# A change to a kernel

A Trainium2 kernel in raw Bass. Each change is traced through the code before it is run; then its result is given, and at the end why.

## The inputs

From the reference program:

~~~python
D_MODEL = 1024
BATCH = 1
SEQ = 256
DEPTH = 1
HG_HEADS = 8
HG_KEY_DIM = 128
HG_VAL_DIM = D_MODEL // HG_HEADS
HG_KEY = HG_HEADS * HG_KEY_DIM
HG_VAL = HG_HEADS * HG_VAL_DIM
HG_CHUNK = 64
SG_GROUPS = 8
SG_GROUP_DIM = 64
SG_WIDTH = SG_GROUPS * SG_GROUP_DIM
SG_CHUNK = 128
FFN_HIDDEN = ((8 * D_MODEL // 3 + 255) // 256) * 256
PLE_DIM = 256
EPS = 1e-6
IN_SPLITS = (HG_KEY, HG_KEY, HG_KEY, HG_VAL, HG_VAL, SG_WIDTH, SG_WIDTH, D_MODEL, D_MODEL)
N_IN = HG_KEY * 3 + HG_VAL * 2 + SG_WIDTH * 2 + D_MODEL * 2
DEPTH_2 = 2
N_MIXERS = 2
FOURIER_GROUPS = 4
FOURIER_GROUP_DIM = D_MODEL // FOURIER_GROUPS
RET_HEADS = 4
RET_QK_DIM = D_MODEL // RET_HEADS
RET_V_DIM = 2 * RET_QK_DIM
RET_CHUNK = 128
ROPE_BASE = 10000.0
D_FF = -(-8 * D_MODEL // (3 * 256)) * 256
_drawn_inputs = setup_inputs
def setup_inputs(seed=0):
    out = dict(first_inputs(seed))
    for name, value in second_inputs(seed + 1).items():
        if name != "x":
            out[name + "_2"] = value
    return out
def setup_inputs(seed=0):
    import zlib
    import numpy as np
    out = dict(_drawn_inputs(seed))
    spreads = {}
    factors = {'sg_b': 2.684,
     'sg_ln_b': 5.742,
     'b_ada_2': 6.359,
     'norm_mix_g_2': 8.0,
     'norm_ffn_g_2': 8.0,
     'final_norm_g_2': 2.824,
     'b_ada_final_2': 4.281}
    for name, (base, spread) in spreads.items():
        noise = np.random.default_rng([zlib.crc32(name.encode()), seed]).standard_normal(out[name].shape)
        drawn = base * np.exp(spread * noise) if base else spread * noise
        out[name] = __import__('jax').numpy.asarray(drawn.astype(out[name].dtype))
    for name, factor in factors.items():
        out[name] = (out[name] * factor).astype(out[name].dtype)
    return out
~~~

## The kernel

This version passes the check below. Parts that the changes do not touch are left out, as marked.

~~~python
from contextlib import ExitStack
import concourse.bass as bass
from concourse import mybir
F32 = mybir.dt.float32
F32R = mybir.dt.float32r
U8 = mybir.dt.uint8
ALU = mybir.AluOpType
ACT = mybir.ActivationFunctionType
AX = mybir.AxisListType
P = 128
S = 256
TT = S // P
D = 1024
KT = D // P
FF = 2816
HALF = 130
FT = FF // P
HEADS = 8
HH = HEADS // 2
# ... lines 20 to 25 stand in the diff
WS = 4
GROUPS = FT // 2
STAGES = [("zu", 2), ("zv", 2), ("qa", 2), ("fa", 2), ("ba", 2), ("zi", 4), ("zg", 4),
          ("qb", 2), ("fb", 2), ("bb", 2), ("ga", 4), ("gb", 4), ("wb", 2), ("wa", 4),
          ("wout", 4), ("ple", 1), ("ffn0", 2 * GROUPS), ("down0", GROUPS), ("pleg", 4),
          ("fo", 4), ("ffn1", 2 * GROUPS), ("down1", GROUPS), ("rva", 4), ("rq", 4), ("rk", 4), ("rvb", 4),
          ("rg", 8), ("ro", 8), ("ffn2", 2 * GROUPS), ("down2", GROUPS)]
W0 = {}
NW = 0
for _name, _n in STAGES:
    W0[_name] = NW
# ... lines 37 to 39 left out
BANKS = 4
# ... lines 41 to 50 left out
ADA_AT = {w: a for a, w in enumerate(ADA_TICKS)}
# ... lines 52 to 54 left out
def stream_order():
    order = [("w", w) for w in range(WS)]
    for w in range(NW):
        if w + WS < NW:
            order.append(("w", w + WS))
# ... lines 60 to 63 left out
AT_RAW = {c: n for n, c in enumerate(ORDER)}
# ... lines 65 to 72 left out
    use, u = {}, 0
# ... lines 74 to 78 left out
        use[name] = u
# ... lines 80 to 107 left out
USE, JOB, RELEASE, SPLIT = plan_psum()
def tile_job(name, t, half=0):
# ... lines 110 to 116 left out
RQ = {}
NRQ = 0
for _name, _n in [("norm0", 2), ("ln", 2), ("pva", 2), ("pvb", 2), ("mix", 4), ("ffn", 2),
                  ("norm2", 2), ("norm3", 2), ("norm4", 2), ("av", 8), ("norm5", 2), ("norm6", 2)]:
    RQ[_name] = NRQ
    NRQ += _n
SS = {q: n + 1 for n, q in enumerate(RQ[name] + t for name, k in [
    ("norm0", 2), ("mix", 4), ("ffn", 2), ("norm2", 2), ("norm3", 2), ("norm4", 2), ("norm5", 2), ("norm6", 2)]
    for t in range(k))}
def program(nc, stream, x, pT, cols, rows, sg_wT, masks, ident, dft, rot, decay, out):
    with ExitStack() as ctx:
# ... lines 128 to 134 left out
        gt = [sb("gt_hi", 112, [P, FT, S], F32R), sb("gt_lo", 134, [P, FT, S], F32R)]
        xres = sb("xres", 156, [P, TT, D])
        xn = sb("xn", 164, [P, TT, D])
# ... lines 138 to 145 left out
        st = sb("st", 175.25, [P, NRQ, 3, 4])
# ... lines 147 to 182 left out
        grow = [sb("grow0", 201.25, [P, D]), sb("grow1", 197.25, [P, D])]
# ... lines 184 to 197 left out
        outb = sb("outb", 185.25, [P, TT, D])
        gfin = sb("gfin", 193.25, [P, D])
        pair = [ctx.enter_context(nc.psum_tensor(f"pair{i}", [P, 2, 512], F32)) for i in range(2)]
        tp = [ctx.enter_context(nc.psum_tensor(f"tp{i}", [P, 512], F32)) for i in range(BANKS)]
        warm = tp[BANKS - 1]
        sems = {}
        def sem(name):
            if name not in sems:
                sems[name] = ctx.enter_context(nc.semaphore(name))
            return sems[name]
# ... lines 208 to 212 left out
        w_used = sem("w_used")
# ... lines 214 to 221 left out
        ss_done = sem("ss_done")
        ms_done = sem("ms_done")
        rstd_done = sem("rstd_done")
        xn_done = sem("xn_done")
        x_ready = sem("x_ready")
# ... lines 227 to 236 left out
        out_done = sem("out_done")
        out_ready = sem("out_ready")
        fin_done = sem("fin_done")
        last_half = sem("last_half")
        consts = sem("consts")
        zg_done = sem("zg_done")
        step = sem("step")
# ... lines 244 to 273 left out
        def mixed(gr):
            return pair[(USE["fo"] + gr // 2) % 2][:, gr % 2, :]
# ... lines 276 to 282 left out
        block = ctx.enter_context(nc.Block())
        @block.sync
        def _(sp):
            sp.dma_start(xres[:, 0, :], x[:, 0, :]).then_inc(x_in[0], 16)
            sp.dma_start(idn[:], ident).then_inc(small_in, 16)
            sp.dma_start(xres[:, 1, :], x[:, 1, :]).then_inc(x_in[1], 16)
            sp.dma_start(col[:], cols).then_inc(small_in, 16)
            for q in range(PIECES):
                sp.dma_start(raw[:, 0, q * 512:(q + 1) * 512], stream[0][:, q * 512:(q + 1) * 512]).then_inc(first_in[q], 16)
            for n in range(1, RAW):
                sp.dma_start(raw[:, n, :], stream[n]).then_inc(landed[n], 16)
# ... lines 294 to 303 stand in the diff
            g.memset(ones[:], 1.0)
            g.memset(expo[:], -0.5).then_inc(consts, 1)
            pool.wait_ge(consts, 1)
            def rsqrt(q, n=1, w=1):
                for r in range(q, q + n):
                    pool.wait_ge(ms_done, r + 1)
                    g.tensor_tensor(st[:, r, 2, 0:w], st[:, r, 1, 0:w], expo[:, 0:w], ALU.pow).then_inc(rstd_done, 1)
            rsqrt(RQ["norm0"], 2)
            pool.wait_ge(hi_done, pieces_done(2))
            pool.dma_start(sgw[:], sg_wT).then_inc(sgu_in, 16)
            pool.dma_start(lnrow[:, 0, :], rows[0:1, 0:512].to_broadcast([P, 512])).then_inc(sgu_in, 16)
            pool.dma_start(lnrow[:, 1, :], rows[0:1, 512:1024].to_broadcast([P, 512])).then_inc(sgu_in, 16)
            pool.wait_ge(hi_done, pieces_done(5))
            pool.dma_start(crow[:], rows[4:5, :].to_broadcast([P, D])).then_inc(crow_in, 16)
            pool.dma_start(hgrow[:].rearrange("p a b -> p (a b)"), rows[1:2, :].to_broadcast([P, D])).then_inc(hg_in, 16)
# ... lines 319 to 323 left out
            pool.dma_start(prow[:].rearrange("p a b -> p (a b)"),
                           rows[2:4, :].rearrange("(o a) b -> o (a b)", o=1).to_broadcast([P, 2 * D])).then_inc(prow_in, 16)
            for t in range(TT):
                pool.wait_ge(tp_done, JOB["tm"] + 2 * t + 2)
                pool.dma_start(xres[:, t, :], x[:, t, :]).then_inc(x_again[t], 16)
# ... lines 329 to 332 left out
            pool.wait_ge(w_used, W0["down0"] + GROUPS)
# ... lines 334 to 342 left out
            rsqrt(RQ["norm6"], 2)
        @block.tensor
        def _(pe):
            def passes(a, b):
                return [(a[1], b[0]), (a[0], b[0]), (a[0], b[1])]
            wsp = (w_hi, w_lo)
# ... lines 349 to 353 left out
            def claim(k):
                if k >= BANKS:
                    name, value = RELEASE[k - BANKS]
                    pe.wait_ge(sem(name), value)
            def wide_part(w, use, c, t):
                for k in range(4):
                    for n, (a, b) in enumerate(passes(ht, wsp)):
                        mm = pe.matmul(pair[use % 2][:, t, :], a[:, 4 * c + k, t * P:(t + 1) * P],
                                       b[:, w % WS, k * 512:(k + 1) * 512],
                                       start=(c == 0 and k == 0 and n == 0), stop=(c == 1 and k == 3 and n == 2))
                if t == TT - 1:
                    mm.then_inc(w_used, 1)
# ... lines 366 to 374 left out
            def feat(w, use, c):
# ... lines 376 to 378 left out
                wv = [a[:, w % WS, :].rearrange("p (k n) -> p k n", k=KT) for a in wsp]
                for m in range(2):
                    for k in range(KT):
                        for n, (a, b) in enumerate(passes(wv, ht)):
                            mm = pe.matmul(pair[use % 2][:, c, m * S:(m + 1) * S], a[:, k, m * P:(m + 1) * P],
                                           b[:, k, :], start=(k == 0 and n == 0), stop=(k == KT - 1 and n == 2))
                mm.then_inc(w_used, 1)
# ... lines 386 to 399 left out
            def outer(w, n, use, src, k0=0, before={}, after={}):
                m = max(0, n - 4)
                order = [(c, t) for c in range(m) for t in range(TT)] + [(c, t) for t in range(TT) for c in range(m, n)]
                for c, t in order:
                    if (c, t) in before:
                        before[c, t]()
# ... lines 406 to 408 left out
                        claim_pair(use + t)
                    for half in range(2):
                        for k in range(2):
                            for m, (a, b) in enumerate([(1, 0), (0, 0), (0, 1)]):
                                mm = pe.matmul(pair[(use + t) % 2][:, half, :], src(a, k0 + 2 * c + k, t),
                                               wsp[b][:, (w + c) % WS, k * D + half * 512:k * D + half * 512 + 512],
                                               start=(c == 0 and k == 0 and m == 0),
                                               stop=(c == n - 1 and k == 1 and m == 2))
                    if t == TT - 1:
                        mm.then_inc(w_used, 1)
                    elif c == n - 1:
# ... lines 420 to 433 stand in the diff
                            before[c, t]()
                        if t == 0:
# ... lines 436 to 443 stand in the diff
                            after[c, t]()
                for c in range(n - 4, n):
# ... lines 446 to 462 stand in the diff
                claim(k)
                for n, a in enumerate(srcs):
                    mm = pe.transpose(tp[k % BANKS][:, n * P:(n + 1) * P], a, idn[:])
                mm.then_inc(tp_done, 1)
            def turn_tile(name, src, t, ready, n):
                def go():
                    pe.wait_ge(ready, n)
                    for half in range(2):
                        turn(tile_job(name, t) + half,
                             [src[:, t, (4 * half + k) * P:(4 * half + k + 1) * P] for k in range(4)])
# ... lines 473 to 475 left out
            def gate_rows(name, n_done, dg=dg):
                pe.wait_ge(dg_done, n_done)
                for half in range(2):
                    k = JOB[name] + half
                    claim(k)
                    for part in range(2):
                        mm = pe.matmul(tp[k % BANKS][:], ones_r[:],
                                       dg[part][:, 4 * half:4 * half + 4, :].rearrange("p a b -> p (a b)"),
                                       start=(part == 0), stop=(part == 1))
                    mm.then_inc(tp_done, 1)
# ... lines 486 to 489 left out
                turned_head(W0[name], USE[name], norm, split)
                hidden(name, jobs, 0)
                for j in range(FIRST, GROUPS):
                    wide(W0[name] + 2 * j, USE[name] + j)
                    hidden(name, jobs, j - 1)
            def down(name, jobs, after, last=False):
                before = {(0, 0): lambda: wait_split(jobs, GROUPS - 2),
                          (GROUPS - 2, 0): lambda: wait_split(jobs, GROUPS - 1),
                          (GROUPS - 1, 0): lambda: wait_split(jobs, GROUPS)}
                after = {(0, 1): lambda: hidden(name.replace("down", "ffn"), jobs, GROUPS - 1), **after}
# ... lines 500 to 506 stand in the diff
                wait_chunk(w)
                for n in range(4):
                    t, half = n // 2, n % 2
                    claim(JOB["ple"] + n)
                    for k in range(2):
                        for m, (a, b) in enumerate([(1, 0), (0, 0), (0, 1)]):
                            mm = pe.matmul(tp[(JOB["ple"] + n) % BANKS][:], pt[a][:, k, t * P:(t + 1) * P],
                                           wsp[b][:, w % WS, k * D + half * 512:k * D + half * 512 + 512],
                                           start=(k == 0 and m == 0), stop=(k == 1 and m == 2))
                    mm.then_inc(tp_done, 1)
                claim_pair(USE["ffn0"])
                pe.matmul(pair[USE["ffn0"] % 2][:, 0, 0:16], ones[:], ones[:, 0:16], start=True, stop=True).then_inc(w_used, 1)
            def levels(half, name):
                job = JOB["pa" if half == 0 else "pb"]
                for lv in range(8):
# ... lines 522 to 525 left out
                    for s in range(2):
                        k = job + 2 * lv + s
                        claim(k)
                        for hd in range(HH):
                            mm = pe.matmul(tp[k % BANKS][:, hd * P:(hd + 1) * P], sk[:, hd, s * P:(s + 1) * P],
                                           sq[:, hd, s * P:(s + 1) * P], start=True, stop=True)
                        mm.then_inc(tp_done, 1)
            def across(half):
# ... lines 534 to 536 left out
                for s in range(2):
# ... lines 538 to 540 left out
                    for hd in range(HH):
                        mm = pe.matmul(tp[k % BANKS][:, hd * P:(hd + 1) * P], ks[:, hd, s * P:(s + 1) * P],
                                       qs[:, hd, (1 - s) * P:(2 - s) * P], start=True, stop=True)
                    mm.then_inc(tp_done, 1)
            def values(half):
                pe.wait_ge(sem("p_copied"), 16 * half + 16)
                pe.wait_ge(sem("off_copied"), 2 * half + 2)
                for t in range(TT):
                    k = JOB["pva" if half == 0 else "pvb"] + t
                    claim(k)
                    for hd in range(HH):
                        for s in range(2):
                            mm = pe.matmul(tp[k % BANKS][:, hd * P:(hd + 1) * P], at[:, s, hd, t * P:(t + 1) * P],
                                           vv[:, s, (HH * half + hd) * P:(HH * half + hd + 1) * P],
                                           start=(s == 0), stop=(s == 1))
                    mm.then_inc(tp_done, 1)
# ... lines 557 to 559 left out
            def first_tile(t, half, ready, n):
                pe.wait_ge(ready, n)
                turn(tile_job("norm0", t, half), [xn[:, t, (4 * half + k) * P:(4 * half + k + 1) * P] for k in range(4)])
            def first_part(c, t, after={}):
                n = SPLIT[tile_job("norm0", t, c)] + 1
                for k in range(4):
# ... lines 566 to 578 left out
                    mm = pe.matmul(out, ht[1][:, ki, tk], w_hi[:, c, wk], start=False, stop=(c == 1 and k == 3))
                    if k in after:
                        after[k]()
                if t == TT - 1:
                    mm.then_inc(w_used, 1)
# ... lines 584 to 597 left out
            for name in ("qa", "fa", "ba"):
                for c in range(2):
                    feat(W0[name] + c, USE[name], c)
                    if name == "ba" and c == 0:
                        pe.wait_ge(ln_done, 2)
                        pe.wait_ge(sgu_in, 48)
                        for t in range(TT):
                            k = JOB["sgu"] + t
                            claim(k)
                            for gr in range(8):
                                mm = pe.matmul(tp[k % BANKS][:, gr * 64:(gr + 1) * 64], sgw[:, gr, :],
                                               vg[:, t, gr * 64:(gr + 1) * 64], start=True, stop=True)
                            mm.then_inc(tp_done, 1)
# ... lines 611 to 625 left out
            outer(W0["wb"], 2, USE["wb"], lambda part, k, t: bt[part][:, t, k * P:(k + 1) * P],
                  after={(0, 0): lambda: across(1), (1, 0): lambda: values(1),
                         (0, 1): turn_tile("ta", zg, 0, a_out, 3)})
            outer(W0["wa"], 4, USE["wa"], tiles(gt),
                  before={(0, 0): lambda: wait_split("ta", 2), (0, 1): lambda: wait_split("ta", 4)},
                  after={(1, 0): turn_tile("ta", zg, 1, a_out, 4),
                         (0, 1): turn_tile("tm", ga, 0, merged, 1)})
            outer(W0["wout"], 4, USE["wout"], tiles(ht),
                  before={(0, 0): lambda: wait_split("tm", 2), (0, 1): lambda: wait_split("tm", 4)},
                  after={(1, 0): turn_tile("tm", ga, 1, merged, 2),
# ... lines 636 to 639 left out
            outer(W0["pleg"], 4, USE["pleg"], tiles(ht),
                  before={(0, 0): lambda: wait_split("tx", 2), (0, 1): lambda: wait_split("tx", 4)},
                  after={(2, 0): turn_tile("tx", xres, 1, x_ready, 4),
                         (2, 1): turn_tile("norm2", xn, 0, xn_done, 5)})
            pe.wait_ge(cs_done, 1)
            def features(name, t, normed):
                for gr in range(4):
# ... lines 647 to 650 left out
                    for d in range(2):
                        for n, (a, b) in enumerate(passes(ht, cs)):
                            mm = pe.matmul(tp[k % BANKS][:, 0:2 * HALF].rearrange("p (a b) -> p a b", a=2),
# ... lines 654 to 656 left out
                    mm.then_inc(tp_done, 1)
            def tokens(name, t, groups):
                for gr in groups:
                    wait_split(name, gr + 1)
                    for m in range(2):
                        for part in range(2):
                            for o, (a, b) in enumerate(passes(tt, cs)):
                                mm = pe.matmul(mixed(gr)[:, m * S:(m + 1) * S],
# ... lines 665 to 668 left out
                    if t:
                        mm.then_inc(mix_done, 1)
# ... lines 671 to 679 left out
            outer(W0["fo"], 4, USE["fo"], tiles(ht),
                  before={(c, 0): lambda c=c: pe.wait_ge(mix_lo, max(c + 1, 2)) for c in range(4)},
                  after={(1, 1): turn_tile("norm3", xn, 0, xn_done, 7)})
# ... lines 683 to 689 left out
            for c in range(4):
# ... lines 691 to 693 left out
                if c:
                    for hd in ((), (0,), (1, 2), (3,))[c]:
                        k = JOB["sc"] + hd
                        claim(k)
                        for s in range(2):
                            for d in range(2):
                                mm = pe.matmul(tp[k % BANKS][:, s * S:(s + 1) * S], kr[:, hd, d, s * P:(s + 1) * P],
                                               qr[:, hd, d, :], start=(d == 0), stop=(d == 1))
                        mm.then_inc(tp_done, 1)
# ... lines 703 to 707 left out
            for c in range(8):
# ... lines 709 to 713 left out
                if c < RH:
                    for t in range(TT):
                        k = JOB["av"] + 2 * c + t
                        claim(k)
                        for s in range(2):
                            for n, (a, b) in enumerate([(ar_lo, vr_hi[:, s, c * RV:(c + 1) * RV]),
                                                        (ar_hi, vr_hi[:, s, c * RV:(c + 1) * RV]), (ar_hi, vr_lo[c][:, s, :])]):
                                mm = pe.matmul(tp[k % BANKS][:], a[:, c, s, t * P:(t + 1) * P], b,
                                               start=(s == 0 and n == 0), stop=(s == 1 and n == 2))
                        mm.then_inc(tp_done, 1)
                elif c > RH:
                    turn_head(c - RH - 1)
            outer(W0["ro"], 8, USE["ro"], tiles(gt),
                  before={(0, 0): lambda: wait_split("ty", 2), (2, 0): lambda: wait_split("ty", 4),
# ... lines 728 to 733 left out
        def _(act):
            sc = nc.scalar
            def split_hi(w):
# ... lines 737 to 742 left out
                sc.activation(w_hi[:, w % WS, :], raw[:, n % RAW, :], ACT.Copy).then_inc(hi_done, 1)
# ... lines 744 to 747 left out
            def evacuate(dst, use, func, scale=1.0, last=True):
                ins = sc.activation(dst, pair[use % 2][:], func, scale=scale)
                if last:
                    ins.then_inc(evac[use % 2], 1)
            def hi(k, dst, src=None):
# ... lines 753 to 755 left out
                sc.activation(dst, src, ACT.Copy).then_inc(t_hi, 1)
            def norm_squares(q, t, n_x):
                act.wait_ge(x_ready, n_x) if n_x else act.wait_ge(x_in[t], 16)
                sc.activation(xn[:, t, :], xres[:, t, :], ACT.Square, accum_out=st[:, q, 0, 0:1]).then_inc(ss_done, 1)
# ... lines 760 to 817 left out
            def value_squares(half):
                for t in range(TT):
# ... lines 820 to 823 left out
                    sc.activation(osq[:, t, :], tp[k % BANKS][:], ACT.Square).then_inc(pv_sq, 1)
# ... lines 825 to 827 left out
            def ffn(name, jobs):
                w, use = W0[name], USE[name]
                for j in range(GROUPS):
# ... lines 831 to 833 left out
                    sc.activation(prod[:, j % 2, :, :], pair[(use + j) % 2][:, :, 0:256], ACT.Silu).then_inc(silu_done, 1)
# ... lines 835 to 841 left out
            def gate_rows(name, row):
                for half in range(2):
                    k = JOB[name] + half
                    act.wait_ge(tp_done, k + 1)
                    sc.activation(row[:, half * 512:(half + 1) * 512], tp[k % BANKS][:], ACT.Copy).then_inc(sem("row_copied"), 1)
# ... lines 847 to 869 left out
            sc.activation(lbt[:, 1, :], lbt[:, 0, :], ACT.Exp).then_inc(lb_e, 1)
# ... lines 871 to 878 left out
            def head_gates(half):
# ... lines 880 to 886 left out
                sc.activation(qf[:], pair[USE[q] % 2][:].rearrange(as4, b=2), ACT.Silu).then_inc(evac[USE[q] % 2], 1)
                if half == 0:
                    act.wait_ge(crow_in, 16)
                    sc.activation(crow[:], crow[:], ACT.Silu).then_inc(ca_done, 1)
# ... lines 891 to 897 left out
                sc.activation(kf[:], pair[USE[f] % 2][:].rearrange(as4, b=2), ACT.Sigmoid, scale=-1.0).then_inc(evac[USE[f] % 2], 1)
# ... lines 899 to 905 left out
                sc.activation(kb[:], pair[USE[b] % 2][:].rearrange(as4, b=2), ACT.Sigmoid, scale=-1.0).then_inc(evac[USE[b] % 2], 1)
# ... lines 907 to 918 left out
            def gated_chunks(half, name0, plan):
                for lv in range(8):
                    w = W0[name0] + lv
                    if lv % 2 == 1:
                        pair_ready(w)
                        dst, func = plan[lv // 2]
# ... lines 925 to 957 left out
            sc.activation(pt[0][:], praw[:], ACT.Copy).then_inc(pt_hi, 1)
# ... lines 959 to 986 left out
            act.wait_ge(x_ready, 4)
            sc.activation(cs[0][:], csr[:], ACT.Copy).then_inc(cs_hi, 1)
# ... lines 989 to 1012 left out
            def mix_his(groups):
                for gr in groups:
                    act.wait_ge(mix_done, gr + 1)
                    sc.activation(ht[0][:, 2 * gr:2 * gr + 2, :], mixed(gr).rearrange("p (a b) -> p a b", a=2),
# ... lines 1017 to 1023 left out
            for w in range(W0["down1"], W0["down1"] + GROUPS - 4):
                if w == W0["down1"] + 4:
                    gate_rows("rows1", grow[1])
# ... lines 1027 to 1030 left out
            def values(name, gr):
# ... lines 1032 to 1034 left out
                sc.activation(vr_hi[:, :, gr * RV:(gr + 1) * RV], pair[(USE[name] + c) % 2][:], ACT.Copy).then_inc(v_hi, 1)
# ... lines 1036 to 1040 left out
            def score_his(heads):
                for hd in heads:
                    act.wait_ge(sem("sc_read"), hd + 1)
                    sc.activation(ar_hi[:, hd, :, :], dt[:, hd, :, :], ACT.Copy).then_inc(ar_his, 1)
# ... lines 1045 to 1048 left out
            def head_his(hd):
                for t in range(TT):
                    turned(JOB["ty"] + 2 * hd + t, gt, hd, t)
            gate_rows("rows2", grow[0])
# ... lines 1053 to 1064 left out
            head_his(3)
            for w in range(W0["ro"] + 1, W0["ro"] + 4):
                tick(w)
            boundary(W0["ro"] + 7, RQ["norm5"], "norm5", 11, moda[:, 3, :], mod[:, 72:80])
            ffn("ffn2", "h2")
            for w in range(W0["down2"], W0["down2"] + GROUPS - 1):
                if w == W0["down2"] + 3:
                    gate_rows("rows3", grow[1])
                tick(w)
                if w == W0["down2"]:
                    hidden_his("h2", GROUPS - 1)
# ... lines 1076 to 1086 stand in the diff
            steps = [0]
            def link(ins):
                steps[0] += 1
                ins.then_inc(step, 1)
                dve.wait_ge(step, steps[0])
            def as_f32(a):
                return a.bitcast(F32)
            whi32 = as_f32(w_hi[:])
            ht32, gt32, tt32 = as_f32(ht[0][:]), as_f32(gt[0][:]), as_f32(tt[0][:])
            def split_lo(w):
                if w >= NW:
# ... lines 1098 to 1100 left out
                v.tensor_tensor(w_lo[:, w % WS, :], raw[:, n % RAW, :], whi32[:, w % WS, :],
                                ALU.subtract).then_inc(raw_done, 1)
            def ada(a):
                n = AT_RAW["a", a]
                wait_landed(dve, n)
                for half in range(2):
                    src = raw[:, n % RAW, half * D:(half + 1) * D]
                    ins = v.scalar_tensor_tensor(out=src, in0=src, scalar=1.0, in1=crow[:], op0=ALU.mult, op1=ALU.mult,
                                                 accum_out=mod[:, 2 * a + half:2 * a + half + 1])
                ins.then_inc(raw_done, 1)
            def tick(w):
                split_lo(w + WS)
                if w in ADA_STATIC:
                    ada(ADA_STATIC[w])
            def ready(use, t, w, halves):
                if t == 0:
                    dve.wait_ge(half_ready, halves)
                else:
                    dve.wait_ge(w_used, w + 1)
            def mean(q):
                dve.wait_ge(ss_done, SS[q])
                v.tensor_scalar(st[:, q, 1, 0:1], st[:, q, 0, 0:1], 1.0 / D, EPS, ALU.mult, ALU.add).then_inc(ms_done, 1)
# ... lines 1123 to 1127 left out
            def norm(q, t, before=None):
                if before is not None:
                    tick(before)
                mean_square(q)
                v.tensor_scalar(xn[:, t, :], xres[:, t, :], st[:, q, 2, 0:1], None, ALU.mult).then_inc(xn_done, 1)
            def scaled(name, t, scale, shift, dst, half=0):
# ... lines 1134 to 1137 left out
                for m in range(4):
                    f = 4 * half + m
                    ins = v.tensor_scalar(dst[:, m * P:(m + 1) * P], tp[k % BANKS][:, m * P:(m + 1) * P],
                                          scale[:, f:f + 1], None if shift is None else shift[:, f:f + 1],
                                          ALU.mult, *(() if shift is None else (ALU.add,)))
                ins.then_inc(sem(RELEASE[k][0]), 1)
            def norm_lo(name, t, half):
                k = tile_job(name, t, half)
                dve.wait_ge(t_hi, SPLIT[k] + 1)
                where = (slice(None), slice(4 * half, 4 * half + 4), slice(t * P, (t + 1) * P))
# ... lines 1148 to 1157 left out
            def lo(k, dst, hi32, src):
                at_least(dve, t_hi, SPLIT[k] + 1)
                v.tensor_tensor(dst, src, hi32, ALU.subtract).then_inc(lo_done, 1)
# ... lines 1161 to 1166 left out
            def post(q, t, use, row):
# ... lines 1168 to 1172 left out
                v.tensor_tensor(xres[:, t, :], xres[:, t, :], xn[:, t, :], ALU.add).then_inc(x_ready, 1)
            def gated_post(t, use, w, halves, row, rows):
                ready(use, t, w, halves)
                dve.wait_ge(sem("row_copied"), rows)
                p = (use + t) % 2
                v.tensor_tensor(two(xn[:, t, :]), pair[p][:], two(row), ALU.mult).then_inc(evac[p], 1)
                wait_evac(dve, use + t)
                v.tensor_tensor(xres[:, t, :], xres[:, t, :], xn[:, t, :], ALU.add).then_inc(x_ready, 1)
# ... lines 1181 to 1187 left out
            def gate_diagonals(gate, read=None, dg=dg):
# ... lines 1189 to 1194 left out
                for part in range(2):
                    ins = v.tensor_tensor(dg[part][:], idn[:].unsqueeze(1).to_broadcast([P, KT, P]),
                                          as_f32(modr[:, part, :]).unsqueeze(2).to_broadcast([P, KT, P]), ALU.mult)
                ins.then_inc(dg_done, 1)
# ... lines 1199 to 1213 left out
            def head_gates(half, read_banks):
                q, f, b = ("qa", "fa", "ba") if half == 0 else ("qb", "fb", "bb")
                def keys(d, name, kx):
                    wait_evac(dve, USE[name])
                    for hd in range(HH):
                        n = 8 * d + HH * half + hd
                        ins = v.tensor_scalar(kx[:, hd, :], kx[:, hd, :], lbt[:, 0, n:n + 1], None, ALU.mult)
                    return ins
                def gates(d, fx):
                    for hd in range(HH):
                        n = 8 * d + HH * half + hd
                        ins = v.tensor_scalar(fx[:, hd, :], fx[:, hd, :], lbt[:, 0, n:n + 1], lbt[:, 4, n:n + 1],
# ... lines 1226 to 1237 left out
                v.tensor_tensor(sk[:], kf[:], kb[:], ALU.add).then_inc(hg_sk0, 1)
# ... lines 1239 to 1269 left out
            def take_scores(half, lv):
                for s in range(2):
# ... lines 1272 to 1276 left out
                    v.copy_predicated(at[:, s, :, s * P:(s + 1) * P], msk[:, lv:lv + 1, :].to_broadcast([P, HH, P]),
                                      tp[k % BANKS][:].rearrange("p (a b) -> p a b", a=HH)).then_inc(sem("p_copied"), 1)
            def head_squares(half, t):
# ... lines 1280 to 1282 left out
                v.tensor_scalar(st[:, q, 1, :], st[:, q, 0, :], 1.0 / P, EPS, ALU.mult, ALU.add).then_inc(ms_done, 1)
            def head_outputs(half, t):
# ... lines 1285 to 1288 left out
                v.tensor_tensor(on[:, t, :].rearrange("p (a b) -> p a b", a=HH),
                                tp[k % BANKS][:].rearrange("p (a b) -> p a b", a=HH),
                                st[:, q, 2, :].unsqueeze(2).to_broadcast([P, HH, P]), ALU.mult).then_inc(sem("pv_read"), 1)
# ... lines 1292 to 1295 left out
            def lo_piece(w, q):
                part = slice(q * 512, (q + 1) * 512)
                dve.wait_ge(hi_done, PIECES * w + q + 1)
                v.tensor_tensor(w_lo[:, w, part], raw[:, w, part], whi32[:, w, part], ALU.subtract).then_inc(raw_done, 1)
# ... lines 1300 to 1340 left out
            for t in range(TT):
# ... lines 1342 to 1344 left out
                v.tensor_scalar(st[:, q, 1, 0:1], mv[:, t, 1:2], EPS, None, ALU.add).then_inc(ms_done, 1)
# ... lines 1346 to 1399 left out
            def merge(t):
                ready(USE["wa"], t, W0["wa"] + 3, 2)
                p = (USE["wa"] + t) % 2
                v.tensor_tensor(two(ga[:, t, :]), two(ga[:, t, :]), pair[p][:], ALU.mult).then_inc(evac[p], 1)
                wait_evac(dve, USE["wa"] + t)
                v.tensor_tensor(ga[:, t, :], ga[:, t, :], gb[:, t, :], ALU.add).then_inc(merged, 1)
# ... lines 1406 to 1426 left out
            def scale_norm(q, t):
                dve.wait_ge(rstd_done, q + 1)
                v.tensor_scalar(xn[:, t, :], xres[:, t, :], st[:, q, 2, 0:1], None, ALU.mult).then_inc(xn_done, 1)
# ... lines 1430 to 1471 left out
            for t in range(TT):
# ... lines 1473 to 1477 left out
                v.tensor_tensor(xres[:, t, :], xres[:, t, :], xn[:, t, :], ALU.add).then_inc(x_ready, 1)
# ... lines 1479 to 1534 left out
            for n, name in enumerate(("rq", "rk")):
                dst = qr if n == 0 else kr
                for m in range(2):
                    tick(W0[name] + 2 * m)
                    use = USE[name] + m
                    dve.wait_ge(w_used, W0[name] + 2 * m + 2)
                    src = pair[use % 2][:].rearrange("p a (x s) -> p (a x) s", x=2)
# ... lines 1542 to 1544 left out
                    v.tensor_tensor(rab[:, 1, :, :], src, rt[:, 1:2, :].to_broadcast([P, 4, S]), ALU.mult).then_inc(evac[use % 2], 1)
# ... lines 1546 to 1548 left out
                    v.tensor_tensor(dst[:, 2 * m:2 * m + 2, 1, :], d[:, :, 0, :], c[:, :, 1, :], ALU.add).then_inc(rot_done, 1)
# ... lines 1550 to 1572 left out
            def gated_head(hd):
                dve.wait_ge(sem("av_read"), 2 * hd + 2)
                wait_evac(dve, USE["rg"] + hd)
                for t in range(TT):
                    z = gg[:, t, hd * RV:(hd + 1) * RV]
                    ins = v.tensor_tensor(z, z, yr[t][:, hd * RV:(hd + 1) * RV], ALU.mult)
                ins.then_inc(y_done, 1)
            def head_los(hd):
                for t in range(TT):
                    turned(JOB["ty"] + 2 * hd + t, gt, gt32, hd, t)
            dve.wait_ge(sem("sc_read"), RH)
            for c in range(5):
                tick(W0["rg"] + c)
                if c < RH:
                    for t in range(TT):
                        k, q = JOB["av"] + 2 * c + t, RQ["av"] + 2 * c + t
                        dve.wait_ge(tp_done, k + 1)
                        link(v.bn_stats(bn[:, t, :], tp[k % BANKS][:]))
                        link(v.bn_aggr(mv[:, t, :], bn[:, t, :]))
                        v.tensor_scalar(st[:, q, 1, 0:1], mv[:, t, 1:2], EPS, None, ALU.add).then_inc(ms_done, 1)
                    for t in range(TT):
                        k, q = JOB["av"] + 2 * c + t, RQ["av"] + 2 * c + t
                        dve.wait_ge(rstd_done, q + 1)
                        v.tensor_scalar(yr[t][:, c * RV:(c + 1) * RV], tp[k % BANKS][:], mv[:, t, 0:1], st[:, q, 2, 0:1],
# ... lines 1597 to 1614 left out
            boundary(W0["ro"] + 7, USE["ro"], 8, grow[0][:], 6, RQ["norm5"], "norm5", moda[:, 3, :], mod[:, 72:80],
# ... lines 1616 to 1629 left out
            tick(w + 6)
            def shifted(t, part):
                q = RQ["norm6"] + t
                return v.scalar_tensor_tensor(out=outb[:, t, part], in0=outb[:, t, part], scalar=st[:, q, 2, 0:1],
                                              in1=grow[0][:, part], op0=ALU.mult, op1=ALU.add)
            q, use = RQ["norm6"], USE["down2"]
            gated_post(0, use, w + GROUPS - 1, 9, grow[1][:], 8)
            dve.wait_ge(sem("row_copied"), 12)
            dve.wait_ge(x_ready, 13)
            v.tensor_tensor(outb[:, 0, :], xres[:, 0, :], gfin[:], ALU.mult).then_inc(fin_done, 1)
            mean_square(q)
# ... lines 1641 to 1663 stand in the diff
    from concourse.bass_utils import run_bass_kernel_spmd
    def get(name):
        return np.ascontiguousarray(inputs[name])
    def deep(w, n):
        k, cols = w.shape
        kt = 2048 // n
        a = w.reshape(k // (kt * P), kt, P, cols // n, n)
        return a.transpose(3, 0, 2, 1, 4).reshape(-1, P, 2048)
    def gate_up(wg, wu):
        return deep(np.stack([wg.reshape(D, -1, 256), wu.reshape(D, -1, 256)], axis=2).reshape(D, -1), 512)
    def across(w):
        return w.T.reshape(-1, 2, P, D).transpose(0, 2, 1, 3).reshape(-1, P, 2 * D)
    def mirrored(w):
        a = w.reshape(-1, 2, P, D)
        return np.stack([a[:, 0], a[:, 1, ::-1]], axis=1).reshape(D, D)
    def outer(w):
        return w.reshape(-1, 2, P, D).transpose(0, 2, 1, 3).reshape(-1, P, 2048)
# ... lines 1681 to 1699 left out
    for half, h in enumerate("ab"):
# ... lines 1701 to 1749 left out
~~~

## The check

Each version is built for the chip and then run in the instruction-level simulator with its race detector on. The run must end, and the outputs must be finite and agree with the reference within bounds. A version can fail by a data race, a semaphore race, a deadlock, NaN or inf, wrong values, a read of memory that it has not written, or a refusal by the build. The simulator fills memory that was never written with NaN and refuses most reads of bytes that still belong to an earlier tile.

## Change 1, to the kernel above

~~~diff
--- before.py
+++ after.py
@@ -20,6 +20,7 @@
 RH = 4
 RV = 512
 EPS = 1e-6
+LAST = ((0, 512), (512, 768), (768, 1024))
 TINY = 1.1754943508222875e-38
 WARM = 18
 RAW = 3
@@ -294,10 +295,10 @@
             for n in range(RAW, NRAW):
                 sp.wait_ge(raw_done, pieces_done(n - RAW))
                 sp.dma_start(raw[:, n % RAW, :], stream[n]).then_inc(landed[n % RAW], 16)
-            for n, (t, a, b) in enumerate([(0, 0, D), (1, 0, 512), (1, 512, D)]):
+            for n, (t, a, b) in enumerate([(0, 0, D)] + [(1, a, b) for a, b in LAST]):
                 sp.wait_ge(out_ready, n + 1)
                 sp.dma_start(out[t, :, a:b], outb[:, t, a:b]).then_inc(out_done, 16)
-            sp.wait_ge(out_done, 48)
+            sp.wait_ge(out_done, 64)
         @block.gpsimd
         def _(pool):
             g = nc.gpsimd
@@ -420,14 +421,15 @@
                         mm.then_inc(half_ready, 1)
                     if (c, t) in after:
                         after[c, t]()
-            def outer_by_halves(w, n, use, src, before, after):
-                def part(c, t, half):
+            def outer_by_pieces(w, n, use, src, before, after):
+                def part(c, t, a0, b0, dst, first=0):
                     for k in range(2):
                         for m, (a, b) in enumerate([(1, 0), (0, 0), (0, 1)]):
-                            mm = pe.matmul(pair[(use + t) % 2][:, half, :], src(a, 2 * c + k, t),
-                                           wsp[b][:, (w + c) % WS, k * D + half * 512:k * D + half * 512 + 512],
-                                           start=(c == 0 and k == 0 and m == 0), stop=(c == n - 1 and k == 1 and m == 2))
+                            mm = pe.matmul(dst, src(a, 2 * c + k, t), wsp[b][:, (w + c) % WS, k * D + a0:k * D + b0],
+                                           start=(c == first and k == 0 and m == 0), stop=(c == n - 1 and k == 1 and m == 2))
                     return mm
+                def part_half(c, t, half):
+                    return part(c, t, half * 512, (half + 1) * 512, pair[(use + t) % 2][:, half, :])
                 for c in range(n - 4):
                     for t in range(TT):
                         if (c, t) in before:
@@ -436,8 +438,8 @@
                             wait_chunk(w + c)
                         if c == 0:
                             claim_pair(use + t)
-                        part(c, t, 0)
-                        mm = part(c, t, 1)
+                        part_half(c, t, 0)
+                        mm = part_half(c, t, 1)
                         if t:
                             mm.then_inc(w_used, 1)
                         if (c, t) in after:
@@ -446,17 +448,21 @@
                     if (c, 0) in before:
                         before[c, 0]()
                     wait_chunk(w + c)
-                    part(c, 0, 0)
-                    mm = part(c, 0, 1)
+                    part_half(c, 0, 0)
+                    mm = part_half(c, 0, 1)
                     if c == n - 1:
                         mm.then_inc(half_ready, 1)
                     if (c, 0) in after:
                         after[c, 0]()
                 for c in range(n - 4, n):
-                    mm = part(c, 1, 0)
+                    mm = part_half(c, 1, 0)
                 mm.then_inc(last_half, 1)
                 for c in range(n - 4, n):
-                    part(c, 1, 1).then_inc(w_used, 1)
+                    mm = part(c, 1, 512, 768, pair[(use + 1) % 2][:, 1, 0:256])
+                mm.then_inc(last_half, 1)
+                pe.wait_ge(sem("row_copied"), 12)
+                for c in range(n - 4, n):
+                    part(c, 1, 768, D, tp[BANKS - 1][:, 0:256], n - 4).then_inc(w_used, 1)
             def tiles(a):
                 return lambda part, k, t: a[part][:, k, t * P:(t + 1) * P]
             def turn(k, srcs):
@@ -500,7 +506,7 @@
                 if not last:
                     outer(W0[name], GROUPS, USE[name], tiles(gt), before=before, after=after)
                 else:
-                    outer_by_halves(W0[name], GROUPS, USE[name], tiles(gt), before, after)
+                    outer_by_pieces(W0[name], GROUPS, USE[name], tiles(gt), before, after)
             def embed():
                 pe.wait_ge(pt_done, 1)
                 w = W0["ple"]
@@ -1076,11 +1082,10 @@
             gate_rows("rows4", gfin)
             gate_rows("rows5", grow[0])
             norm_squares(RQ["norm6"], 0, 13)
-            for half in range(2):
-                act.wait_ge(x_ready, 14 + half)
-                part = slice(half * 512, (half + 1) * 512)
-                sc.activation(xn[:, 1, part], xres[:, 1, part], ACT.Square,
-                              accum_out=st[:, RQ["norm6"] + 1, 0, half:half + 1]).then_inc(ss_done, 1)
+            for n, (a, b) in enumerate(LAST):
+                act.wait_ge(x_ready, 14 + n)
+                sc.activation(xn[:, 1, a:b], xres[:, 1, a:b], ACT.Square,
+                              accum_out=st[:, RQ["norm6"] + 1, 0, n:n + 1]).then_inc(ss_done, 1)
         @block.vector
         def _(dve):
             v = nc.vector
@@ -1641,23 +1646,30 @@
             dve.wait_ge(fin_done, 1)
             shifted(0, slice(0, D)).then_inc(out_ready, 1)
             q, use = q + 1, use + 1
-            for half in range(2):
-                dve.wait_ge(w_used, w + GROUPS) if half else dve.wait_ge(last_half, 1)
-                part = slice(half * 512, (half + 1) * 512)
-                link(v.tensor_tensor(xn[:, 1, part], pair[use % 2][:, half, :], grow[1][:, part], ALU.mult))
-                v.tensor_tensor(xres[:, 1, part], xres[:, 1, part], xn[:, 1, part], ALU.add).then_inc(x_ready, 1)
-                dve.wait_ge(x_ready, 14 + half)
-                v.tensor_tensor(outb[:, 1, part], xres[:, 1, part], gfin[:, part], ALU.mult).then_inc(fin_done, 1)
-                dve.wait_ge(ss_done, SS[q] + half)
-                if half == 0:
+            for n, (a, b) in enumerate(LAST):
+                final = n == len(LAST) - 1
+                dve.wait_ge(w_used, w + GROUPS) if final else dve.wait_ge(last_half, n + 1)
+                bank = tp[BANKS - 1][:, 0:256] if final else pair[use % 2][:, n, 0:b - a]
+                link(v.tensor_tensor(xn[:, 1, a:b], bank, grow[1][:, a:b], ALU.mult))
+                v.tensor_tensor(xres[:, 1, a:b], xres[:, 1, a:b], xn[:, 1, a:b], ALU.add).then_inc(x_ready, 1)
+                dve.wait_ge(x_ready, 14 + n)
+                v.tensor_tensor(outb[:, 1, a:b], xres[:, 1, a:b], gfin[:, a:b], ALU.mult).then_inc(fin_done, 1)
+                dve.wait_ge(ss_done, SS[q] + n)
+                if n == 0:
                     link(v.tensor_scalar(st[:, q, 1, 1:2], st[:, q, 0, 0:1], 1.0 / D, EPS, ALU.mult, ALU.add))
                 else:
-                    v.scalar_tensor_tensor(out=st[:, q, 1, 0:1], in0=st[:, q, 0, 1:2], scalar=1.0 / D, in1=st[:, q, 1, 1:2],
-                                           op0=ALU.mult, op1=ALU.add).then_inc(ms_done, 1)
+                    c = 0 if final else n + 1
+                    ins = v.scalar_tensor_tensor(out=st[:, q, 1, c:c + 1], in0=st[:, q, 0, n:n + 1], scalar=1.0 / D,
+                                                 in1=st[:, q, 1, n:n + 1], op0=ALU.mult, op1=ALU.add)
+                    ins.then_inc(ms_done, 1) if final else link(ins)
+                if n == 1:
+                    rest = slice(*LAST[2])
+                    link(v.tensor_tensor(xn[:, 1, rest], pair[use % 2][:, 1, 256:512], grow[1][:, rest], ALU.mult))
+                    link(v.tensor_tensor(xres[:, 1, rest], xres[:, 1, rest], xn[:, 1, rest], ALU.add))
             dve.wait_ge(rstd_done, q + 1)
-            dve.wait_ge(fin_done, 3)
-            for half in range(2):
-                shifted(1, slice(half * 512, (half + 1) * 512)).then_inc(out_ready, 1)
+            dve.wait_ge(fin_done, 1 + len(LAST))
+            for a, b in LAST:
+                shifted(1, slice(a, b)).then_inc(out_ready, 1)
 def kernel(**inputs):
     import numpy as np
     import concourse.bacc as bacc
~~~

### Trace

1. Hunks in order.
- `LAST` is three column ranges: 0:512, 512:768, 768:1024.
- Sync: four output DMAs instead of three, `out_ready` 1..4, `out_done` 64.
- Tensor: `outer_by_pieces` gets a general `part(c, t, a0, b0, dst, first)`. Token tile 1's chunks 7..10 are split in three, the third piece going to `tp[3][:, 0:256]`, with a second `last_half` increment and a wait on `row_copied` 12.
- `down`: the call is renamed.
- Scalar: three squares into `st[:, q, 0, 0..2]`.
- Vector: three passes over `xn`, `xres`, `outb`; `st[:, q, 1, 0..2]`; an extra product and add for 768:1024 in pass 1; `fin_done` 4; `out_ready` 4.

2. Tensor arithmetic. `FT` = 22, so `GROUPS` = 11 and n-4 = 7. For c = 0..6, `part_half` writes both 512-column banks of both pairs, with start at c = 0. This matches the old operands: `half * 512` to `(half + 1) * 512`, offset `k * D + a0`. For t = 1:
- c = 7..10 adds columns 0:512 into bank half 0.
- c = 7..10 adds 512:768 into `[:, 1, 0:256]`.
- c = 7..10 computes 768:1024 in `tp[3]`.

Columns 256:512 of the second pair bank therefore keep only chunks 0..6. Does the result still include all eleven? In pass 1 Vector multiplies `pair[...][:, 1, 256:512]` by `grow[1][:, rest]` and adds it to `xres`. In pass 2 it does the same with `bank = tp[BANKS - 1][:, 0:256]`. The gate distributes over the sum, so the total is complete and each half is added once.

3. Start and written bits. In piece 2, `first=0` and c >= 7, so start is False. The bits of that bank were set by chunk 0's 512-wide matmul, and the later ones accumulate. In piece 3, `first = n - 4 = 7`, so start is True only at c = 7, k = 0, m = 0. That clears the bits of `tp[3]`'s bank and overwrites 256 columns; 23 further matmuls add. Stop falls at c = 10, k = 1, m = 2. No other accumulation group is printed as open in `tp[3]`; the gate-row jobs end with their own stop.

Columns 256:512 of the pair bank never receive a matmul with stop. Is reading them legal? The Trainium skill's PSUM page says `last_mm` has no observable effect and that a synchronised read of a partial sum is allowed on hardware. Whether the checker adds a rule of its own is not printed; this stays a small risk.

4. Who held `tp[3]` before? The new writes use no `claim`, only `pe.wait_ge(sem("row_copied"), 12)`. Scalar's `gate_rows` increments once per half. The waits of 8 for rows3 and 12 after `gate_rows("rows5", grow[0])` fit rows0..rows5 at two each. Value 12 means the last copy out of the `tp` ring for rows5 has completed, and Scalar's queue is FIFO, so rows4's copies came before it. rows4 and rows5 are four jobs, one round of `BANKS` = 4, if they are the last four. Scalar takes rows3, then rows4 and rows5, with `hidden_his("h2", GROUPS - 1)` at the first `down2` trip, before rows3. This agrees with their being last, so `tp[3]`'s last reader is one of the four copies, or something earlier that was released by a claim. The job table itself is left out.

5. Can that wait hang? Scalar's rows4 and rows5 copies need `tp_done` from the tensor queue. The hooks that issue those matmuls are in left-out lines. If they stood after the `down` call, the new wait would block its own producer. The `after` hooks of `outer_by_pieces` run for c < 7 and for (c, 0) only, all before the wait. Vector needs `row_copied` 12 to process token tile 0, work meant to overlap the tile 1 pieces, so hooks inside `down2` are the natural reading. Scalar's `norm_squares(RQ["norm6"], 0, 13)` comes after the copies, so its dependence on `x_ready` 13 does not feed back. No cycle shows in printed lines.

6. Bank collisions during the tail.
- Pass 0 waits `last_half` 1 and reads half 0's bank while the tensor engine writes half 1's bank.
- Pass 1 waits `last_half` 2, attached to piece 2's last matmul. Matmuls complete in program order, so every write to half 1's bank is finished. It reads 0:256 and then 256:512 there while piece 3 writes `tp[3]`, a separate bank.
- Pass 2 waits `w_used >= w + 11`. Tile 1 increments are 7 in the first loop and 4 in piece 3, 11 in total, so the last matmul is covered and `tp[3]` is complete.

`last_half` rises only on the tensor engine, once per piece, so no other increment can meet either wait.

7. Vector and Scalar on `xn` and `xres`. After pass 1 raises `x_ready` to 15, Scalar squares `xres[:, 1, 512:768]` into `xn` at the same columns. Vector writes `xn` and `xres` at 768:1024 for `rest` only after its wait for `ss_done` at `SS[q] + 1`, which that square raises. The ranges are disjoint. Both `rest` operations go through `link`, which waits on their completion. Pass 2 then overwrites `xn[:, 1, 768:1024]`, links, adds, and raises `x_ready` to 16. Scalar reads 768:1024 only after 16, and its write to `xn` there follows the add that read `xn`. Do older readers of `xn` tile 1 matter? The tensor transposes precede `last_half` on the same in-order queue.

8. Statistics. For n = 0, `st[q,1,1]` = s0/D + EPS. For n = 1, c = 2: `st[q,1,2]` = `st[q,0,1]`/D + `st[q,1,1]`, linked. For n = 2, c = 0: `st[q,1,0]` = `st[q,0,2]`/D + `st[q,1,2]`, raising `ms_done` once, as `rsqrt` expects. The last dimension of `st` is 4, so column 2 exists. The waits `SS[q] + n` match three `ss_done` increments in order; norm6 tile 1 is last, so nothing later shifts. EPS enters once.

9. Output counts. `fin_done` is 1 from tile 0 plus 3, against a wait for `1 + len(LAST)` = 4. `out_ready` is 1 + 3 = 4, and sync waits for 1, 2, 3, 4 before DMAs of (0, 0:1024), (1, 0:512), (1, 512:768), (1, 768:1024). Four DMAs of 16 give 64, awaited only as the full total, so sharing the semaphore hides nothing. Each `shifted` slice matches its DMA.

10. Legality. The new Vector operations take one PSUM tensor and one SBUF tensor, fp32, starting at partition 0, and write SBUF. The matmul outputs are 256 fp32 columns inside one bank. `a0` and `b0` do not clash with the inner `a, b`. There is no new allocation.

11. Weighing. No certain fault was found. The riskiest new access is piece 3's overwrite of `tp[3]`, closed by `pe.wait_ge(sem("row_copied"), 12)`. What remains is the unseen placement of the rows4/rows5 hooks (a hang if late) and the read of columns 256:512, which no matmul with stop writes. The forecast is that the version passes.

Verdict before the run: it passes the check (chance of passing: 85 in 100).

### Result

The version passed the check. It also gave the right result on a Trainium2 chip.

## Why change 1 passed

A near version failed with a data race:

~~~text
PsumBankConflict: PSUM bank conflict (core 0): DVE READ(pair0) and the earlier PE WRITE(pair0) both use PSUM bank 1, partitions 0-31, and nothing orders them: the earlier instruction is PE instruction #5622 and engine DVE is only synchronized with PE instructions through #5615.
Prior Instruction I-6923 :  PE Matmult out=[dt.float32@pair0_set+768:[[1024, 128], [1, 256]]] in=[dt.float32r@w_hi_50_set+6912:[[8192, 128], [1, 256]], dt.float32r@gt_lo_55_set+4224:[[5632, 128], [1, 128]]] start_tensor_calc=False stop_tensor_calc=False tile_size=(128, 128) tile_position=(0, 0) 
[cut]
~~~

From that version to this one (the hunks that bear on the fault; 3 others are left out):

~~~diff
--- before.py
+++ after.py
@@ -422,14 +422,13 @@
                     if (c, t) in after:
                         after[c, t]()
-            def outer_by_halves(w, n, use, src, before, after):
-                def part(c, t, a0, b0):
-                    half = a0 // 512
+            def outer_by_pieces(w, n, use, src, before, after):
+                def part(c, t, a0, b0, dst, first=0):
                     for k in range(2):
                         for m, (a, b) in enumerate([(1, 0), (0, 0), (0, 1)]):
-                            mm = pe.matmul(pair[(use + t) % 2][:, half, a0 - 512 * half:b0 - 512 * half], src(a, 2 * c + k, t),
-                                           wsp[b][:, (w + c) % WS, k * D + a0:k * D + b0],
-                                           start=(c == 0 and k == 0 and m == 0),
-                                           stop=(c == n - 1 and k == 1 and m == 2 and b0 % 512 == 0))
+                            mm = pe.matmul(dst, src(a, 2 * c + k, t), wsp[b][:, (w + c) % WS, k * D + a0:k * D + b0],
+                                           start=(c == first and k == 0 and m == 0), stop=(c == n - 1 and k == 1 and m == 2))
                     return mm
+                def part_half(c, t, half):
+                    return part(c, t, half * 512, (half + 1) * 512, pair[(use + t) % 2][:, half, :])
                 for c in range(n - 4):
                     for t in range(TT):
@@ -450,16 +449,19 @@
                         before[c, 0]()
                     wait_chunk(w + c)
-                    part(c, 0, 0, 512)
-                    mm = part(c, 0, 512, D)
+                    part_half(c, 0, 0)
+                    mm = part_half(c, 0, 1)
                     if c == n - 1:
                         mm.then_inc(half_ready, 1)
                     if (c, 0) in after:
                         after[c, 0]()
-                for a, b in LAST[:-1]:
-                    for c in range(n - 4, n):
-                        mm = part(c, 1, a, b)
-                    mm.then_inc(last_half, 1)
                 for c in range(n - 4, n):
-                    part(c, 1, *LAST[-1]).then_inc(w_used, 1)
+                    mm = part_half(c, 1, 0)
+                mm.then_inc(last_half, 1)
+                for c in range(n - 4, n):
+                    mm = part(c, 1, 512, 768, pair[(use + 1) % 2][:, 1, 0:256])
+                mm.then_inc(last_half, 1)
+                pe.wait_ge(sem("row_copied"), 12)
+                for c in range(n - 4, n):
+                    part(c, 1, 768, D, tp[BANKS - 1][:, 0:256], n - 4).then_inc(w_used, 1)
             def tiles(a):
                 return lambda part, k, t: a[part][:, k, t * P:(t + 1) * P]
@@ -1648,5 +1650,5 @@
                 final = n == len(LAST) - 1
                 dve.wait_ge(w_used, w + GROUPS) if final else dve.wait_ge(last_half, n + 1)
-                bank = pair[use % 2][:, a // 512, a % 512:a % 512 + b - a]
+                bank = tp[BANKS - 1][:, 0:256] if final else pair[use % 2][:, n, 0:b - a]
                 link(v.tensor_tensor(xn[:, 1, a:b], bank, grow[1][:, a:b], ALU.mult))
                 v.tensor_tensor(xres[:, 1, a:b], xres[:, 1, a:b], xn[:, 1, a:b], ALU.add).then_inc(x_ready, 1)
@@ -1661,8 +1663,12 @@
                                                  in1=st[:, q, 1, n:n + 1], op0=ALU.mult, op1=ALU.add)
                     ins.then_inc(ms_done, 1) if final else link(ins)
+                if n == 1:
+                    rest = slice(*LAST[2])
+                    link(v.tensor_tensor(xn[:, 1, rest], pair[use % 2][:, 1, 256:512], grow[1][:, rest], ALU.mult))
+                    link(v.tensor_tensor(xres[:, 1, rest], xres[:, 1, rest], xn[:, 1, rest], ALU.add))
             dve.wait_ge(rstd_done, q + 1)
             dve.wait_ge(fin_done, 1 + len(LAST))
-            for half in range(2):
-                shifted(1, slice(half * 512, (half + 1) * 512)).then_inc(out_ready, 1)
+            for a, b in LAST:
+                shifted(1, slice(a, b)).then_inc(out_ready, 1)
 def kernel(**inputs):
     import numpy as np
~~~

The easiest place to break is Vector's read of columns 512:768 while the tensor engine is still producing 768:1024. The rule, from the PSUM skill page and the message, is that ordering goes by bank and quadrant, not by column.

In the near version the last piece wrote the same bank: the message's output offset 768 in `pair0` is column 256 of bank 1. Its operand offsets give chunk c = 8, k = 0, the seventh matmul of that piece, which fits #5622 against a synchronisation through #5615. Vector had waited only for `last_half` 2, so its read of the pair bank met that write. The blamed read is likely the 512:768 one, since the message gives no Vector columns.

Here `tp[BANKS - 1][:, 0:256], n - 4` sends that piece to another bank and restarts accumulation there. `last_half` 2 then covers every write to the pair's bank. Chunks 0..6 of 768:1024 are taken from `pair[use % 2][:, 1, 256:512]` in pass 1 and chunks 7..10 from `tp[3]` after `w_used`, so the sum is complete. `pe.wait_ge(sem("row_copied"), 12)` orders the overwrite of `tp[3]` after the gate-row copies.

The near version on a chip: not run; the skill page describes such a collision, even at disjoint columns, as a hardware error.

The trace in hindsight. The forecast was right. Step 6 decided it: piece 3 writes "`tp[3]`, a separate bank", so `last_half` 2 is enough; steps 2 and 3 show the split sum is complete, with 24 matmuls, one starting and 23 adding.

Step 6 has a false phrase: `last_half` rises "once per piece". It rises twice, after pieces 1 and 2; piece 3 increments only `w_used`, four times. Step 10 is too broad as well: only the gate products read PSUM, while the new add into `xres[:, 1, rest]` takes two SBUF tensors, both starting at partition 0, so its verdict stands.

Steps 4 and 5 rested on left-out lines: the job table and the placement of the rows4 and rows5 matmuls. The passing run settles both in the simulator: no hang, no conflict on `tp[3]`. It also settles the read of columns 256:512, which no matmul with stop writes, after piece 2's stop in the same bank, and the chip result agrees.

To carry over. When a matmul's output is cut into column pieces so that another engine can read early, check that the piece still being computed lies in a different PSUM bank from the one read, and that a moved piece restarts its accumulation and waits for the new bank's last reader.
